# A change to a kernel

A Trainium2 kernel in raw Bass. Each change is traced through the code before it is run; then its result is given, and at the end why.

## The inputs

From the reference program:

~~~python
D_MODEL = 1024
BATCH = 1
SEQ = 512
DEPTH = 1
MIX_WIDTH = D_MODEL
GMLP_WIDTH = MIX_WIDTH // 2
RWKV_WIDTH = MIX_WIDTH - GMLP_WIDTH
HEAD_DIM = 64
GMLP_HEADS = GMLP_WIDTH // HEAD_DIM
RWKV_HEADS = RWKV_WIDTH // HEAD_DIM
CHUNK = 128
DECAY_LORA = 32
ICLR_LORA = 32
GATE_LORA = 96
RWKV_PROJ = 3 * RWKV_WIDTH + DECAY_LORA + ICLR_LORA + GATE_LORA
IN_WIDTH = 2 * GMLP_WIDTH + RWKV_PROJ
N_GROUPS = 4
EXPERTS_PER_GROUP = 8
N_EXPERTS = N_GROUPS * EXPERTS_PER_GROUP
TOP_K = 2
EXPERT_HIDDEN = 512
MOE_BLOCK = 128
RMS_EPS = 1e-6
LN_EPS = 1e-5
GN_EPS = 64e-5
DEPTH_2 = 2
PLE_DIM = 256
N_EVEN = (DEPTH_2 + 1) // 2
N_ODD = DEPTH_2 // 2
SSD_HEADS = 16
SSD_HEAD_DIM = 64
SSD_INNER = SSD_HEADS * SSD_HEAD_DIM
SSD_GROUPS = 2
SSD_HPG = SSD_HEADS // SSD_GROUPS
SSD_STATE = 128
SSD_CONV = 4
SSD_CHUNK = 128
SSD_XBC = SSD_INNER + 2 * SSD_GROUPS * SSD_STATE
SC_DIM = 1024
SC_CONV = 3
MIX_IN = SSD_INNER + SSD_XBC + SSD_HEADS + 3 * SC_DIM
MIX_OUT = SSD_INNER + SC_DIM
def setup_inputs(seed=0):
    out = dict(first_inputs(seed))
    for name, value in second_inputs(seed + 1).items():
        if name != "x":
            out[name + "_2"] = value
    return out
def setup_inputs(seed=0):
    import zlib
    import numpy as np
    out = dict(_drawn_inputs(seed))
    spreads = {}
    factors = {'ada_b': 4.974,
     'norm1_g': 3.462,
     'gmlp_ln_w': 7.621,
     'gmlp_ln_b': 29.05,
     'gmlp_bs': 3.46,
     'rwkv_w2': 6.962,
     'rwkv_a0': 2.727,
     'rwkv_k_k': 26.138,
     'rwkv_k_a': 5.449,
     'rwkv_gn_w': 27.071,
     'rwkv_gn_b': 46.335,
     'norm2_g': 3.524,
     'router_group_b': 8.0,
     'router_expert_b': 22.628,
     'ssd_conv_b_2': 8.0,
     'ssd_d_2': 4.399,
     'ssd_norm_w_2': 29.595,
     'b_qkv_2': 8.0,
     'attn_sinks_2': 8.0,
     'b_o_2': 5.052,
     'b_ple_gate_2': 8.0}
    for name, (base, spread) in spreads.items():
        noise = np.random.default_rng([zlib.crc32(name.encode()), seed]).standard_normal(out[name].shape)
        drawn = base * np.exp(spread * noise) if base else spread * noise
        out[name] = jnp.asarray(drawn.astype(out[name].dtype))
    for name, factor in factors.items():
        out[name] = (out[name] * factor).astype(out[name].dtype)
    return out
~~~

## The kernel

This version passes the check below. Parts that the changes do not touch are left out, as marked.

~~~python
from contextlib import ExitStack
import numpy as np
import concourse.bass as bass
from concourse import mybir
ALU = mybir.AluOpType
ACT = mybir.ActivationFunctionType
AX = mybir.AxisListType
F32 = mybir.dt.float32
I32 = mybir.dt.int32
F32R = mybir.dt.float32r
P = 128
SEQ = 512
D = 1024
KT = D // P
NCH = SEQ // P
HD = 64
LEVELS = 7
RAW = 4
RING = 8
UNIT = 2048
N_EXP = 32
# ... lines 22 to 32 stand in the diff
HS = FT // 2 + 1
GATE_TILES = (range(HS), range(HS, FT))
HALF_UNITS = (((0, 6), (6, 5)), ((11, 6), (17, 5)))
# ... lines 36 to 116 left out
def dense_plan():
    plan = []
    def unit(group, nk, nc, fill):
# ... lines 120 to 186 left out
FAST_NO = {u: i for i, u in enumerate(FAST)}
# ... lines 188 to 191 left out
def raw_plan():
    slot, use, before = ([None] * len(PLAN) for _ in range(3))
    last, uses = [None] * RAW, [0] * RAW
    for i, u in enumerate(LOAD_ORDER):
        g = PLAN[u][0]
        if u < FIRST_FFN:
            at = i % RAW
        else:
            first_down = g[0] == "down" and g[2:] == (1, 0)
            ways = 2 if g[0] == "gu" or (g[0] == "down" and g[2] == 0) or first_down else\
                3 if g[0] in ("down", "ple_w") else 4
            at = min(range(ways), key=lambda i: last[i])
        uses[at] += 1
        slot[u], use[u], before[u], last[at] = at, uses[at], last[at], u
    return slot, use, before
RAW_SLOT, RAW_USE, RAW_BEFORE = raw_plan()
BLOCK_KINDS = [("gu", 0), ("gu", 1), ("gu", 2), ("gu", 3), ("d", 0), ("d", 1)]
ROUND = (("gu", 0), ("gu", 2), ("d", 0), ("gu", 1), ("d", 1), ("gu", 3))
BLOCK_ORDER = [(kind, j, p - (kind == "d")) for p in range(PAIRS + 1) for kind, j in ROUND
               if 0 <= p - (kind == "d") < PAIRS]
# ... lines 212 to 218 stand in the diff
          for q in ([(*g, h) for h in range({"zv": 2, "ple_w": 4}[g[0]])] if g[0] in ("zv", "ple_w") else [g])]
GROUP_NO = {g: i for i, g in enumerate(GROUPS)}
LAST_GROUP = ("ple_g", 1, 3)
MIX_ORDER = (0, 3, 1, 2)
def aux_plan():
# ... lines 224 to 228 left out
    def two(name, d, lv):
# ... lines 230 to 254 left out
AUX_NO = {name: i for i, name in enumerate(AUX)}
# ... lines 256 to 277 left out
        self.eng, self.sem, self.n = eng, sem, 0
# ... lines 279 to 284 left out
def build(nc, x_t, params, w_dense, p_t, w_moe, out_t, stop=None):
    ctx = ExitStack()
    with ctx:
        at_byte = [SBUF_AT]
        def sb(name, cols_):
            at = at_byte[0]
            at_byte[0] += -(-cols_ * 4 // 32) * 32
            return nc.alloc_sbuf_tensor_at(name, [P, cols_], F32, offset=at)
        sem = Named(nc, ctx)
# ... lines 294 to 305 left out
        psD = ctx.enter_context(nc.psum_tensor("psD", [P, 2, 2, 512], F32))
        psA = ctx.enter_context(nc.psum_tensor("psA", [P, 4, 512], F32))
# ... lines 308 to 315 left out
        def flat(lo, n):
            return arena[:, lo:lo + n]
        def area(lo, tiles):
            return arena[:, lo:lo + tiles * SEQ].rearrange("p (k t) -> p k t", k=tiles)
        X, H, SQA, YC = area(0, 8), area(4096, 8), area(8192, 8), area(22528, 8)
# ... lines 321 to 371 left out
        def area_r(lo, tiles):
            if (lo, tiles) not in rounded:
                rounded[lo, tiles] = nc.alloc_sbuf_tensor_at(f"rounded{lo}_{tiles}", [P, tiles * SEQ], F32R,
                                                             offset=arena_at + 4 * lo)
# ... lines 376 to 426 left out
        def two_banks(name):
            at = AUX_NO[name] % 4
            assert at % 2 == 0
            return psA[:, at:at + 2, :]
        def diagonal(t, b):
            return t[32 * b:32 * b + 32].rearrange("p (j o t) -> p o j t", j=4, o=2)[:, :, :, 32 * b:32 * b + 32]
        def inverse_of(c, b):
# ... lines 434 to 450 stand in the diff
        at = [0]
        def take_small(n, *shape):
            lo = at[0]
            at[0] += n
            v = msmall[:, lo:lo + n]
            if len(shape) == 2:
                return v.rearrange("p (a b) -> p a b", a=shape[0])
            if len(shape) == 3:
                return v.rearrange("p (a b c) -> p a b c", a=shape[0], b=shape[1])
            return v
        LG, GD, GE, GV, OHG = (take_small(n, 4, n // 4) for n in (144, 16, 16, 16, 16))
        GM, GP, GS, M1, M2, E2, W1, W2, T4 = (take_small(4, 4, 1) for _ in range(9))
        SEL, D1, V8, OH1, SEL2, OH2 = (take_small(32, 4, 8) for _ in range(6))
# ... lines 464 to 473 stand in the diff
        IDT, IDV = take_small(BLOCKS + 1), take_small(BLOCKS + 1)
        BOH = take_small(8 * BLOCKS, 8, BLOCKS)
        SOH = flat(MB + 8704, 1024).rearrange("p (n t) -> p n t", n=8)
# ... lines 477 to 483 stand in the diff
        def x_tiles(b, i):
            n = KT * (P, P // 2)[i]
            return flat(16896 + 2304 * b + KT * P * i, n).rearrange("p (k t) -> p k t", k=KT)
        def h_tiles(i):
            return flat(22528 + 512 * i, (512, 256)[i]).rearrange("p (k t) -> p k t", k=4)
        def block_tile(kind, j):
            n = BLOCK_KINDS.index((kind, j))
            t = ring[:, 2 * UNIT * n:2 * UNIT * (n + 1)] if n < 4 else flat(24576 + 2 * UNIT * (n - 4), 2 * UNIT)
            return t.rearrange("p (e n) -> p e n", e=2)
# ... lines 493 to 499 left out
        gate_bank, up_bank, y_banks = psD[:, 0, 0, :], psD[:, 0, 1, :], psD[:, 1, :, :]
        x_banks, h_bank = psA[:, 0:2, :], psA[:, 2, :]
        side_bank, y_side = psA[:, 2, :], psA[:, 3, :]
        XO, SG, HO = flat(16896, 1024), HB[0], flat(22528, 512)
        FILL_BANK = {"x": psD[:, 1, :, :], "xs": psA[:, 3, :], "h": psA[:, 0, :], "hs": psA[:, 1, :]}
        def filled_in(eng, name):
            eng.wait_ge(sem("t_filled"), FILL_NO[name] + 1)
        def fill_taken(eng, name):
# ... lines 508 to 513 stand in the diff
                return FILL_BANK[what].rearrange("p b (k t) -> p (b k) t", k=4)
            if what == "h":
                return FILL_BANK[what].rearrange("p (k t) -> p k t", k=4)
            return FILL_BANK[what][:, 0:(KT if what == "xs" else 4) * 64].rearrange("p (k t) -> p k t", t=64)
        def fill_target(name):
            what, p = name
            if what[0] == "x":
                return x_tiles(p % 2, what == "xs")
            return h_tiles(what == "hs")
        def bc(ap, shape, axis):
            return ap.unsqueeze(axis).to_broadcast(shape)
        def expert_unit(e, j, tile):
            return tile, w_moe[e, j].rearrange("e p n -> p (e n)")
        def over_tile(j):
# ... lines 528 to 544 stand in the diff
            for i in range(N_FIRST, N_FIRST + 2):
                load_dense(i)
            sp_.wait_ge(sem("over_ready"), 1)
            n_over = sp_.value_load(over_i[0:1, MAX_OVER:MAX_OVER + 1], min_val=0, max_val=MAX_OVER)
            with sp_.If(n_over > 0):
                sp_.wait_ge(sem("m_used"), len(BLOCK_ORDER))
                for b in range(MAX_OVER):
                    ex = sp_.value_load(over_i[0:1, b:b + 1], min_val=0, max_val=N_EXP - 1)
                    for j in range(6):
                        if j == 4:
                            sp_.wait_ge(sem("o_gu"), b + 1)
                        dst, src = expert_unit(bass.ds(ex, 1), j, over_tile(j))
                        sp_.dma_start(dst, src).then_inc(sem("o_weights"), 16)
# ... lines 558 to 572 left out
        def scatter_side(pool, p):
            return pool.indirect_dma_start(side_rows, bass.IndirectOffsetOnAxis(ap=side_i[:, p:p + 1], axis=0),
                                           YS[1], None, bounds_check=4 * SEQ - 1, oob_is_err=False)
        def scatter(pool, e, buf):
            return pool.indirect_dma_start(pair_rows, bass.IndirectOffsetOnAxis(ap=pair_i[:, e:e + 1], axis=0),
                                           buf, None, bounds_check=2 * SEQ - 1, oob_is_err=False)
# ... lines 579 to 585 left out
        PRE2 = flat(MB + 22528, 512)
        def moe_pool(pool, step):
            partial_sum(pool, step, [SQA[:, k, :] for k in range(6)], PRE2, "sq2", 0)
# ... lines 589 to 596 stand in the diff
            step(pool.iota(DESC, [[-1, 8]], base=8, channel_multiplier=0, allow_small_or_imprecise_dtypes=True))
# ... lines 598 to 627 stand in the diff
                    pool.nop().then_inc(sem("diag"), 1)
                if p > 0:
                    scatter_pair(p - 1)
            n_over = pool.value_load(over_i[0:1, MAX_OVER:MAX_OVER + 1], min_val=0, max_val=MAX_OVER)
            with pool.If(n_over > 0):
                for b in range(MAX_OVER):
                    gather(pool, OVER + b, XG[0]).then_inc(sem("o_x"), 16)
                    pool.wait_ge(sem("o_ys"), b + 1)
                    scatter(pool, OVER + b, YS[0]).then_inc(sem("o_stored"), 16)
                    pool.wait_ge(sem("o_stored"), (b + 1) * 16)
        def moe_act(act, step, root, ahead, x_hi):
            for k in range(KT):
                act.wait_ge(sem("x_mixed"), k + 1)
                act.activation(SQA[:, k, :], X[:, k, :], ACT.Square).then_inc(sem("sq2"), 1)
# ... lines 642 to 656 left out
                    act.wait_ge(freed(n_), AUX_NO[n_] // 4 + 1)
                act.dma_start(token_rows[P * m:P * m + P, :], HT[:, m, :]).then_inc(sem("rows_out"), 16)
            def take_rows(name):
# ... lines 660 to 666 stand in the diff
                act.activation(HB[1][64:128], side_bank[0:64], ACT.Silu).then_inc(sem("silu_done"), 1)
            def y_copy(p):
                block_done(act, ("d", 1, p))
# ... lines 670 to 672 left out
                    act.wait_ge(sem("over_ready"), 1)
                act.activation(YS[0].rearrange("p (h n) -> p h n", h=2), y_banks, ACT.Copy).then_inc(sem("y_copied"), 1)
# ... lines 675 to 681 stand in the diff
                if p > 0:
# ... lines 683 to 696 stand in the diff
                    act.wait_ge(sem("o_xt"), b + 1)
                    act.activation(XO, x_banks, ACT.Copy).then_inc(sem("o_xe"), 1)
# ... lines 699 to 701 left out
                    act.activation(YS[0], y_banks, ACT.Copy).then_inc(sem("o_ys"), 1)
# ... lines 703 to 719 left out
        def moe_vector(dve, step, take, inv_sqrt, ahead, x_lo, by_token):
# ... lines 721 to 739 left out
            dve.nop().then_inc(sem("routed"), 1)
# ... lines 741 to 753 left out
            le = LG[:, :, 4:36].rearrange("p m (g e) -> p m e g", g=4)
# ... lines 755 to 759 left out
            dve.tensor_tensor(E2, M2, M1, ALU.subtract).then_inc(sem("logit_diff"), 1)
            for oh, full in ((OH1, OHA), (OH2, OHB)):
                step(dve.tensor_tensor(full, bc(OHG, [P, 4, 4, 8], 3), bc(oh, [P, 4, 4, 8], 2), ALU.mult))
            f32v = "p m g e -> p m (g e)"
            A32, B32 = OHA.rearrange(f32v), OHB.rearrange(f32v)
            step(dve.tensor_tensor(OHS, A32, B32, ALU.add))
            dve.nop().then_inc(sem("routed"), 1)
            rk = ("rank",)
            ready(dve, rk)
            inside, total = (bank(rk)[:, lo:lo + 128].rearrange("p (m e) -> p m e", m=4) for lo in (0, 128))
            for m in range(1, 4):
# ... lines 771 to 795 stand in the diff
            step(dve.tensor_tensor(BOH, bc(IOTA[:, 0:BLOCKS], [P, 8, BLOCKS], 1), bc(BLK, [P, 8, BLOCKS], 2),
                                   ALU.is_equal))
            step(dve.tensor_tensor(BOH, BOH, bc(PAIR, [P, 8, BLOCKS], 2), ALU.mult))
            for h in range(2):
# ... lines 800 to 805 stand in the diff
            step(dve.tensor_scalar(T4, E2, 1.0, None, ALU.add))
            step(dve.reciprocal(T4, T4))
            step(dve.tensor_tensor(W1, GP, T4, ALU.mult))
            step(dve.tensor_tensor(W2, W1, E2, ALU.mult))
            ix = ("idx",)
            ready(dve, ix)
            idt, idv = IDT[:, 0:BLOCKS], IDV[:, 0:BLOCKS]
            take(ix, dve.tensor_scalar(idv, bank(ix)[:, 0:BLOCKS], NONE, None, ALU.add))
            step(dve.tensor_scalar(idt, idv, float(SEQ), -float(SEQ), ALU.is_ge, ALU.mult))
# ... lines 815 to 841 stand in the diff
                if p > 0:
                    dve.wait_ge(sem("y_stored1"), 16 * p)
                dve.tensor_copy(YS[1], y_side).then_inc(sem("y_side_copied"), 1)
            def take_side_rows(name):
                filled_in(dve, name)
                dve.tensor_copy(fill_target(name), fill_source(name)).then_inc(sem(f"{name[0]}_taken"), 1)
# ... lines 848 to 864 stand in the diff
            n_over = dve.value_load(over_i[0:1, MAX_OVER:MAX_OVER + 1], min_val=0, max_val=MAX_OVER)
            with dve.If(n_over > 0):
                with dve.Fori(0, MAX_OVER) as b:
# ... lines 868 to 897 left out
        def moe_tensor(pe, aux, filled, dense, colsum, product, keep_clock, spread):
# ... lines 899 to 912 left out
            pe.wait_ge(sem("routed"), 1)
# ... lines 914 to 923 left out
            pe.wait_ge(sem("routed"), 2)
# ... lines 925 to 929 left out
            for n in range(8):
                pe.wait_ge(sem("routed"), n // 4 + 3)
# ... lines 932 to 938 left out
            def gate_up(tiles):
                for i, t in enumerate(tiles):
                    w = t.rearrange("p (k n) -> p k n", k=2)
                    for k in range(2):
                        kk_ = 2 * i + k
# ... lines 944 to 947 left out
            def down(tiles):
                for i, t in enumerate(tiles):
                    w = t.rearrange("p (k n) -> p k n", k=2)
                    for h in range(2):
                        for k in range(2):
                            kk_ = 2 * i + k
# ... lines 954 to 960 left out
            for n in range(4):
                pe.wait_ge(sem(f"aux_free{n}"), (AUX_NO[("idx",)] - n) // 4 + 1)
# ... lines 963 to 965 left out
            def fill(name):
                what, p = name
                if what[0] == "x":
                    pe.wait_ge(sem(f"xg_in{int(what == 'xs')}"), 16 * (p + 1))
                    src = XG[what == "xs"]
                    if p > 2:
                        pe.wait_ge(sem("y_copied" if what == "x" else "y_side_copied"), p - 2)
# ... lines 973 to 979 stand in the diff
                for k in range(KT if what[0] == "x" else 4):
                    rows_ = src[0:P if what in ("x", "h") else 64, P * k:P * k + P]
                    if what == "x":
                        mm = pe.transpose(FILL_BANK[what][:, k // 4, P * (k % 4):P * (k % 4) + P], rows_, ident)
                    elif what == "h":
                        mm = pe.transpose(FILL_BANK[what][:, P * k:P * k + P], rows_, ident)
                    else:
                        mm = pe.transpose(FILL_BANK[what][:, 64 * k:64 * k + 64], rows_, ident[0:64, 0:64])
                mm.then_inc(sem("t_filled"), 1)
            def four_groups(bank_, rows, weights, start, stop_):
                for g in range(4):
                    mm = pe.matmul(bank_[32 * g:32 * g + 32], rows(g), weights(g), start=start, stop=stop_)
                return mm
            def gate_up_block(j, p):
                pe.wait_ge(sem(f"m_in_gu{j}"), 16 * (p + 1))
                w = block_tile("gu", j).rearrange("p e (k n) -> p e k n", k=2)
                main, side = x_tiles(p % 2, 0), x_tiles(p % 2, 1)
# ... lines 997 to 1023 stand in the diff
                w = block_tile("d", i).rearrange("p e (k n) -> p e k n", k=2)
# ... lines 1025 to 1045 stand in the diff
            fill(("xs", 0))
# ... lines 1047 to 1053 stand in the diff
                    down_block(0, p - 1)
                gate_up_block(1, p)
                if p > 0:
# ... lines 1057 to 1067 stand in the diff
                with pe.Fori(0, MAX_OVER) as b:
                    pe.wait_ge(sem("o_x"), (b + 1) * 16)
                    x_rows(None, 0, "o_xt")
# ... lines 1071 to 1205 left out
        def second_pool(pool, step):
# ... lines 1207 to 1231 left out
            step(pool.affine_select(out=BAND[:, P:2 * P], in_=BAND[:, P:2 * P], compare_op=ALU.is_ge, fill=NEG,
                                    base=0, pattern=[[-1, P]], channel_multiplier=1))
# ... lines 1234 to 1238 left out
        def second_act(act, step, root, ahead, x_hi):
# ... lines 1240 to 1331 left out
            def layer_norm(n, root_done=lambda: None, part_done=lambda k: None):
                for k in range(KT):
                    act.wait_ge(sem("ln_c"), KT * n + k + 1)
                    act.activation(SQ2K[:, k, :], X[:, k, :], ACT.Square).then_inc(sem("ln_sq"), 1)
# ... lines 1336 to 1339 left out
                def add_bias(k):
                    part_ready(act, (("gu", "ple")[n % 2], layer), k)
                    act.activation(X[:, k, :], X[:, k, :], ACT.Identity, bias=bias[k]).then_inc(sem("ln_x"), 1)
# ... lines 1343 to 1350 left out
            for layer in range(2):
# ... lines 1352 to 1424 left out
                def plain_silu(j):
                    group_ready(act, ("gu", layer, j))
                    act.activation(SGT[j], dbank(("gu", layer, j))[:, 0, :], ACT.Silu).then_inc(sem("ffn_silu"), 1)
# ... lines 1428 to 1503 left out
        def second_vector(dve, step, take, inv_sqrt, ahead, x_lo, by_token):
# ... lines 1505 to 1537 left out
            def softplus_end(x, s_, s2, q_):
# ... lines 1539 to 1548 left out
                last = acs.rearrange("h (c t) -> h c t", c=4)[:, :, P - 1]
# ... lines 1550 to 1614 left out
            for c in (1, 2):
                for g in range(2):
                    n_ = ("stt", c, g)
                    hs_ = slice(512 * g, 512 * g + 512)
                    if c == 1:
                        first = ("stt", 0, g)
                        dve.wait_ge(freed(first), AUX_NO[first] // 4 + 1)
# ... lines 1622 to 1682 left out
            def layer_norm(n):
# ... lines 1684 to 1698 left out
                for k in range(KT + 1):
# ... lines 1700 to 1702 left out
                    if k >= 1:
                        part_hi_ready(dve, (("gu", "ple")[n % 2], layer), k - 1)
                        dve.scalar_tensor_tensor(X_P[1][:, k - 1, :], X[:, k - 1, :],
                                                 pc(f"ln_{which}_b", 8 * layer + k - 1), X_P[0][:, k - 1, :],
                                                 ALU.add, ALU.subtract).then_inc(sem("x_lo"), 1)
# ... lines 1708 to 1729 left out
            for layer in range(2):
# ... lines 1731 to 1738 left out
                def input_sums():
# ... lines 1740 to 1742 left out
                    dve.tensor_tensor(t1, xq[0][0], xq[0][1], ALU.subtract).then_inc(sem("x_sums"), 1)
                    dve.wait_ge(sem("x_sums"), 4 * layer + 1)
                    dve.scalar_tensor_tensor(t2, t1, -1.0, xq[1][1], ALU.mult, ALU.subtract).then_inc(sem("x_sums"), 1)
                    dve.tensor_tensor(t3, xq[1][1], xq[0][1], ALU.subtract).then_inc(sem("x_sums"), 1)
                    dve.wait_ge(sem("x_sums"), 4 * layer + 2)
                    dve.scalar_tensor_tensor(t4, t2, -1.0, xq[1][0], ALU.mult, ALU.subtract).then_inc(sem("x_sums"), 1)
# ... lines 1749 to 1756 left out
                def pair_lo(s, which):
                    dve.wait_ge(sem("pair_hi"), 2 * s + which + 1)
                    hi, lo_ = (G13, G24)[which][layer]
                    dve.tensor_tensor(lo_, (S13, S24)[which], hi, ALU.subtract).then_inc(sem("pair_lo"), 1)
# ... lines 1761 to 1785 left out
                def hidden_lo(s):
# ... lines 1787 to 1789 left out
                    dve.tensor_tensor(lo_, CB[s % 2][:, 0:2, :], hi, ALU.subtract).then_inc(sem("x_lo"), 1)
# ... lines 1791 to 1913 left out
        def second_tensor(pe, aux, filled, dense, colsum, weights, product, tile_of, spread_stat, keep_clock):
# ... lines 1915 to 2038 left out
            def seven_products(s, run):
                layer, (ab, dc) = layer_of(s), fast_banks(s)
                def fast(bank_, w, i, x, start):
                    for k in range(4):
                        ws = [v[:, QUARTER * i + P * k:QUARTER * i + P * k + P] for v in w]
                        xs = [v(k) for v in x]
# ... lines 2045 to 2088 left out
            for layer in range(2):
# ... lines 2090 to 2158 left out
                for half, run in enumerate(halves_of(layer)):
# ... lines 2160 to 2163 left out
                    for j in range(4):
# ... lines 2165 to 2167 left out
                        dense(("down", layer, half, j),
                              lambda k: (HID_P[0][:, k % HS, :], HID_P[1][:, k % HS, :]),
                              at=("hid", layer) if j == 0 else None, order=lambda k, half=half: FT // 2 * half + k)
# ... lines 2171 to 2175 left out
        def finish(sp_):
            ends = (2, 4, 6, 7, 8) if stop is None else (8,)
            for i, end in enumerate(ends):
                at = slice(SEQ * ends[i - 1] if i else 0, SEQ * end)
                sp_.wait_ge(sem("result"), i + 1)
                sp_.dma_start(out_t[:, at], XF[:, at]).then_inc(sem("stored"), 16)
            sp_.wait_ge(sem("stored"), 16 * len(ends))
        @block.sync
        def _(sp_):
# ... lines 2185 to 2204 left out
            for i in LOAD_ORDER[:N_FIRST]:
# ... lines 2206 to 2211 left out
                if i == last_unit(("zu", 1)) + RAW:
                    for n, h in ((1, 0), (0, 1)):
                        at = g1_at if n == 0 else g2_at
                        sp_.wait_ge(sem("units_done"), last_unit(("zu", h)) + 1)
                        sp_.dma_start(ring[:, at:at + UNIT], w_dense[len(PLAN) + n]).then_inc(sem(f"gm{n + 1}_in"), 16)
# ... lines 2217 to 2226 left out
        def _(pool):
# ... lines 2228 to 2239 left out
            step(pool.affine_select(out=strict_u, in_=strict_u, compare_op=ALU.is_gt, fill=0.0,
                                    base=0, pattern=[[1, P]], channel_multiplier=-1))
            step(pool.affine_select(out=pair[:, 1, :], in_=pair[:, 1, :], compare_op=ALU.is_ge, fill=0.0,
                                    base=0, pattern=[[1, P]], channel_multiplier=-1))
# ... lines 2244 to 2272 left out
            pool.affine_select(out=ws, in_=ws, compare_op=ALU.is_ge, fill=0.0, base=0,
                               pattern=[[0, 8], [1, P]], channel_multiplier=-1).then_inc(sem("ws_causal"), 1)
# ... lines 2275 to 2296 left out
        def _(act):
# ... lines 2298 to 2303 left out
            def cut(n):
# ... lines 2305 to 2309 left out
                src = raw_quarters(FAST_NO[u], 1, 3) if u in FAST_NO else ring_of(u, nk, nco)
                act.activation(parts_of(u, nk, nco)[0], src, ACT.Copy).then_inc(sem("w_hi"), 1)
            ahead = Ahead(cut)
            ahead.limit = last_unit(("zu", 1))
            def x_hi(dst, src, **kw):
                act.activation(dst, src, ACT.Identity if kw else ACT.Copy, **kw).then_inc(sem("x_hi"), 1)
# ... lines 2316 to 2411 left out
            def chain_copy(name, c, dst, src):
                chain_ready(act, name, c)
                act.activation(dst, src, ACT.Copy).then_inc(sem("chain_free"), 1)
# ... lines 2415 to 2469 left out
        def _(dve):
# ... lines 2471 to 2492 left out
            def cut(n):
# ... lines 2494 to 2497 left out
                src = raw_quarters(FAST_NO[u], 1, 3) if u in FAST_NO else ring_of(u, nk, nco)
                dve.tensor_tensor(lo_, src, hi, ALU.subtract).then_inc(sem("w_lo"), 1)
            ahead = Ahead(cut)
            ahead.limit = last_unit(("zu", 1))
            def x_lo(name, k, both, src):
                part_hi_ready(dve, name, k)
                dve.tensor_tensor(both[1][:, k, :], src, both[0][:, k, :], ALU.subtract).then_inc(sem("x_lo"), 1)
# ... lines 2505 to 2538 left out
            def halves(name, h, buf, first):
                ahead.enter((name, h))
                for b in range(2):
# ... lines 2542 to 2544 left out
                    dve.scalar_tensor_tensor(buf[:, j, 1:SEQ], dbank((name, h))[:, b, 0:SEQ - 1], pc("mu_r", n),
                                             buf[:, j, 1:SEQ], ALU.mult, ALU.add).then_inc(sem("shift_b"), 1)
# ... lines 2547 to 2782 left out
            def yc_lo(k, dst, src, hi):
                part_hi_ready(dve, "yc", k)
                dve.tensor_tensor(dst, src, hi, ALU.subtract).then_inc(sem("x_lo"), 1)
# ... lines 2786 to 2812 left out
            for h in range(4):
                ahead.enter(("w_out", h))
                group_ready(dve, ("w_out", h))
                for b in range(2):
                    j = 2 * h + b
                    dve.scalar_tensor_tensor(X[:, j, :], dbank(("w_out", h))[:, b, :], mod[:, 16 + j:17 + j],
                                             X[:, j, :], ALU.mult, ALU.add).then_inc(sem("x_mixed"), 1)
# ... lines 2820 to 2829 left out
        def _(pe):
# ... lines 2831 to 2898 left out
            def modulation(c, j, unit):
# ... lines 2900 to 2903 left out
                at = PCOL["c"][0]
# ... lines 2905 to 2909 left out
            def to_column(name, row, n, last):
                out = aux(name)
                pe.wait_ge(freed(last), AUX_NO[last] // 4 + 1)
# ... lines 2913 to 3028 left out
            def hs(t, h):
# ... lines 3030 to 3238 left out
    for i, (_, nk, nco, fill) in enumerate(PLAN):
# ... lines 3240 to 3255 left out
~~~

## The check

Each version is built for the chip and then run in the instruction-level simulator with its race detector on. The run must end, and the outputs must be finite and agree with the reference within bounds. A version can fail by a data race, a semaphore race, a deadlock, NaN or inf, wrong values, a read of memory that it has not written, or a refusal by the build. The simulator fills memory that was never written with NaN and refuses most reads of bytes that still belong to an earlier tile.

## Change 1, to the kernel above

~~~diff
--- before.py
+++ after.py
@@ -22,11 +22,12 @@
 N_GRP = 4
 EPG = N_EXP // N_GRP
 HID = 512
-CAP = 96
-MAX_OVER = (2 * SEQ - 1) // CAP
-SPLIT = -(-SEQ // CAP)
 PAIRS = N_EXP // 2
 LOW_ROWS = 64
+SIDE_ROWS = 32
+SIDE_SLOTS = 4
+MAX_OVER = 2 * SEQ // (LOW_ROWS + 1)
+OVER_STEPS = -(-(SEQ - LOW_ROWS) // P)
 SBUF_AT = 16512
 FF = 2816
 FT = FF // P
@@ -212,7 +213,8 @@
 BLOCK_NO = {b: i for i, b in enumerate(BLOCK_ORDER)}
 FILL_ORDER = [("x", 0), ("xs", 0)]
 for _p in range(PAIRS + 1):
-    FILL_ORDER += [(_w, _p + 1) for _w in ("x", "xs") if _p + 1 < PAIRS] + [(_w, _p - 1) for _w in ("h", "hs") if _p > 0]
+    FILL_ORDER += [(_w, _p + 1) for _w in ("x", "xs") if _p + 1 < (PAIRS if _w == "x" else SIDE_SLOTS)]
+    FILL_ORDER += [(_w, _p - 1) for _w in ("h", "hs") if 0 <= _p - 1 < (PAIRS if _w == "h" else SIDE_SLOTS)]
 FILL_NO = {name: i for i, name in enumerate(FILL_ORDER)}
 GROUPS = [q for g in dict.fromkeys(p[0] for p in PLAN)
           if g[0] != "ada" and not (g[0] == "gu" and g[2] >= PLAIN_GU)
@@ -434,17 +436,18 @@
             return INV_T[32 * b:32 * b + 32].rearrange("p (o c j i) -> p o c j i", o=2, c=NCH, j=4)[:, :, c]
         FILLED_XI = [(32, 64, 0, 32), (96, P, 64, 96)]
         FILLED_XT = [(0, 32, 32, 64), (64, 96, 96, P), (0, 64, 64, P)]
-        SIDE, OVER = PAIRS, 2 * PAIRS
+        SIDE, OVER = PAIRS, PAIRS + SIDE_SLOTS
         BLOCKS = OVER + MAX_OVER
         X0_P = parts(14336, 27648, 8)
         token_rows = nc.dram_tensor("token_rows", (SEQ, D), F32, kind="Internal").ap()
         pair_rows = nc.dram_tensor("pair_rows", (2 * SEQ, D), F32, kind="Internal").ap()
-        ints = nc.alloc_sbuf_tensor_at("ints", [P, 136], I32, offset=at_byte[0])
+        ints = nc.alloc_sbuf_tensor_at("ints", [P, 112], I32, offset=at_byte[0])
         idx = ints[:, 0:BLOCKS]
-        over_i = ints[:, 44:56]
-        pair_i = ints[:, 56:56 + BLOCKS]
-        side_i = ints[:, 100:100 + PAIRS]
-        side_in = ints[:, 116:116 + PAIRS]
+        over_i = ints[:, 36:37 + MAX_OVER]
+        pair_i = ints[:, 52:52 + BLOCKS]
+        side_i = ints[:, 88:88 + SIDE_SLOTS]
+        side_in = ints[:, 92:92 + SIDE_SLOTS]
+        order_i = ints[:, 96:96 + PAIRS]
         MB = 8192
         HT = flat(MB, 4096).rearrange("p (m d) -> p m d", m=4)
         msmall = flat(MB + 4096, 2560)
@@ -464,10 +467,11 @@
         TMP = take_small(128, 4, 8, 4)
         OHAB = take_small(256, 2, 128)
         OHA, OHB = (OHAB[:, i, :].rearrange("p (m g e) -> p m g e", m=4, g=4) for i in range(2))
+        over_at = at[0]
         OHS, RK, QQ, TA, BASE = (take_small(128, 4, 32) for _ in range(5))
         TB = take_small(256, 2, 128)
         CNT, OVB, INC, BAS, ONE = (take_small(32) for _ in range(5))
-        ROW, BLK, EO = take_small(8), take_small(8), take_small(12)
+        ROW, BLK, EO = take_small(8), take_small(8), take_small(MAX_OVER + 1)
         DESC = take_small(8)
         EID, PAIR = take_small(32), take_small(8)
         IOTA = take_small(P)
@@ -477,7 +481,11 @@
         LGT = flat(MB + 22528, 512)
         NONE = float(4 * SEQ)
         HIGH = TMP.rearrange("p m e g -> p m (e g)")
-        HALF_E, ROW0, SIDE_V = flat(32768, 32), flat(32800, 32), flat(32832, PAIRS)
+        SLOT_E, ROW0, SIDE_V = flat(32768, 32), flat(32800, 32), flat(32832, SIDE_SLOTS)
+        KEY, KEY0, RANK, ORDER = (flat(32836 + PAIRS * i, PAIRS) for i in range(4))
+        MORE, LEFT = take_small(32), take_small(32)
+        PAIR_2 = TB.rearrange("p c n -> p (c n)").rearrange("p (a b) -> p a b", a=PAIRS)
+        OVER_LE = msmall[:, over_at:over_at + 32 * MAX_OVER].rearrange("p (b e) -> p b e", e=32)
         XG = [flat(MB + 6656 + 1024 * i, 1024) for i in range(2)]
         HB = [flat(21504 + 512 * i, 512) for i in range(2)]
         YS = [flat(12800, 1024), flat(13824, 512)]
@@ -508,6 +516,10 @@
             eng.wait_ge(sem(f"{name[0]}_taken"), name[1] + 1)
         def block_done(eng, b):
             eng.wait_ge(sem("m_used"), BLOCK_NO[b] + 1)
+        def main_count(p):
+            return p + 1 + min(p, SIDE_SLOTS)
+        def side_count(p):
+            return 2 * p + 2
         def fill_source(name):
             what, p = name
             if what == "x":
@@ -528,17 +540,24 @@
             return flat(24576 + UNIT * (j % 4), UNIT)
         def moe_sync(sp_, load_dense):
             sp_.wait_ge(sem("units_done"), N_FIRST)
+            pair_weights = w_moe.rearrange("(q e) u p n -> q e u p n", e=2)
+            pair_at = {}
             def load(kind, j, p):
-                src = w_moe[2 * p:2 * p + 2, j + 4 * (kind == "d")].rearrange("e p n -> p e n")
-                sp_.dma_start(block_tile(kind, j), src).then_inc(sem(f"m_in_{kind}{j}"), 16)
+                unit = pair_weights[0:1, :, j + 4 * (kind == "d")] if p == 0 else\
+                    pair_weights[bass.ds(pair_at[p], 1), :, j + 4 * (kind == "d")]
+                sp_.dma_start(block_tile(kind, j), unit.rearrange("q e p n -> p (q e) n"))\
+                   .then_inc(sem(f"m_in_{kind}{j}"), 16)
             for j in (0, 2, 1, 3):
                 load("gu", j, 0)
             sp_.wait_ge(sem("rows_out"), 16 * 4)
             for j in range(2):
                 load("d", j, 0)
+            sp_.wait_ge(sem("routed"), 5)
             for b in BLOCK_ORDER:
                 kind, j, p = b
                 if p + 1 < PAIRS:
+                    if b == ("gu", 0, p):
+                        pair_at[p + 1] = sp_.value_load(order_i[0:1, p + 1:p + 2], min_val=0, max_val=PAIRS - 1)
                     block_done(sp_, b)
                     load(kind, j, p + 1)
             block_done(sp_, ("gu", 1, PAIRS - 1))
@@ -589,8 +608,9 @@
             pool.wait_ge(sem("moe_start"), 1)
             step(pool.iota(PAIR, [[P, 8]], base=-int(NONE), channel_multiplier=1, allow_small_or_imprecise_dtypes=True))
             step(pool.iota(EID, [[1, 32]], base=0, channel_multiplier=0, allow_small_or_imprecise_dtypes=True))
-            step(pool.iota(HALF_E, [[1, PAIRS], [0, 2]], base=0, channel_multiplier=0,
+            step(pool.iota(KEY0, [[-1, PAIRS]], base=PAIRS - 1, channel_multiplier=0,
                            allow_small_or_imprecise_dtypes=True))
+            step(pool.memset(KEY0[:, 0:1], float(4 * SEQ * PAIRS)))
             step(pool.iota(ROW0, [[0, PAIRS], [LOW_ROWS, 2]], base=0, channel_multiplier=0,
                            allow_small_or_imprecise_dtypes=True))
             step(pool.iota(IOTA, [[1, P]], base=0, channel_multiplier=0, allow_small_or_imprecise_dtypes=True))
@@ -598,30 +618,34 @@
             step(pool.memset(ONE, 1.0))
             step(pool.memset(BASE, 0.0))
             pool.nop().then_inc(sem("moe_consts"), 1)
-            pool.wait_ge(sem("routed"), 5)
+            pool.wait_ge(sem("routed"), 6)
             pool.wait_ge(sem("rows_out"), 16 * 4)
             def gather_pair(p):
                 if p > 0:
                     filled_in(pool, ("x", p - 1))
                 gather(pool, p, XG[0]).then_inc(sem("xg_in0"), 16)
+                if p >= SIDE_SLOTS:
+                    return
                 if p > 0:
                     filled_in(pool, ("xs", p - 1))
                 else:
-                    pool.wait_ge(sem("routed"), 6)
+                    pool.wait_ge(sem("routed"), 7)
                 gather_side(pool, p).then_inc(sem("xg_in1"), 16)
             def scatter_pair(p):
                 pool.wait_ge(sem("y_copied"), p + 1)
                 scatter(pool, p, YS[0]).then_inc(sem("y_stored0"), 16)
+                if p >= SIDE_SLOTS:
+                    return
                 pool.wait_ge(sem("y_side_copied"), p + 1)
                 scatter_side(pool, p).then_inc(sem("y_stored1"), 16)
             gather_pair(0)
             gather_pair(1)
-            pool.wait_ge(sem("routed"), 7)
+            pool.wait_ge(sem("routed"), 8)
             for p in range(PAIRS + 1):
                 if p + 2 < PAIRS:
                     gather_pair(p + 2)
                 elif p + 2 == PAIRS:
-                    filled_in(pool, ("xs", PAIRS - 1))
+                    filled_in(pool, ("x", PAIRS - 1))
                     for n in range(8):
                         w = (W1, W2)[n // 4].rearrange("p m a -> p (m a)")[:, n % 4:n % 4 + 1]
                         step(pool.tensor_scalar(DIAG[n], ident, w, None, ALU.mult))
@@ -660,7 +684,7 @@
                 filled_in(act, name)
                 act.activation(fill_target(name), fill_source(name), ACT.Copy).then_inc(sem(f"{name[0]}_taken"), 1)
             def silu(p):
-                act.wait_ge(sem("gu_done"), 2 * p + 1)
+                act.wait_ge(sem("gu_done"), main_count(p))
                 act.activation(HB[0], gate_bank, ACT.Silu).then_inc(sem("silu_done"), 1)
             def side_silu(p):
                 block_done(act, ("gu", 3, p))
@@ -675,7 +699,7 @@
             act.wait_ge(sem("rows_out"), 16 * 4)
             take_rows(("x", 0))
             for p in range(PAIRS):
-                if p > 0:
+                if 0 <= p - 1 < SIDE_SLOTS:
                     side_silu(p - 1)
                 if p + 1 < PAIRS:
                     take_rows(("x", p + 1))
@@ -683,14 +707,13 @@
                     take_rows(("h", p - 1))
                     y_copy(p - 1)
                 silu(p)
-            side_silu(PAIRS - 1)
             take_rows(("h", PAIRS - 1))
             ahead.limit = len(PLAN)
             ahead(N_FIRST)
             y_copy(PAIRS - 1)
             ahead(N_FIRST + 1)
             for i in range(2):
-                act.wait_ge(sem(f"y_stored{i}"), 16 * PAIRS)
+                act.wait_ge(sem(f"y_stored{i}"), 16 * (PAIRS, SIDE_SLOTS)[i])
             n_over = act.value_load(over_i[0:1, MAX_OVER:MAX_OVER + 1], min_val=0, max_val=MAX_OVER)
             with act.If(n_over > 0):
                 with act.Fori(0, MAX_OVER) as b:
@@ -771,25 +794,38 @@
                 step(dve.tensor_tensor(BASE[:, m, :], BASE[:, m - 1, :], total[:, m - 1, :], ALU.add))
             step(dve.tensor_tensor(CNT, BASE[:, 3, :], total[:, 3, :], ALU.add))
             take(rk, dve.tensor_tensor(RK, BASE, inside, ALU.add))
-            step(dve.tensor_scalar(OVB, CNT, float(CAP), None, ALU.is_gt))
-            for n in range(2, SPLIT):
-                step(dve.scalar_tensor_tensor(OVB, CNT, float(n * CAP), OVB, ALU.is_gt, ALU.add))
+            two = CNT.rearrange("p (q o) -> p q o", o=2)
+            step(dve.tensor_tensor(KEY, two[:, :, 0], two[:, :, 1], ALU.max))
+            step(dve.scalar_tensor_tensor(KEY, KEY, float(PAIRS), KEY0, ALU.mult, ALU.add))
+            step(dve.tensor_tensor(PAIR_2, bc(KEY, [P, PAIRS, PAIRS], 1), bc(KEY, [P, PAIRS, PAIRS], 2), ALU.is_gt))
+            step(dve.tensor_reduce(RANK, PAIR_2, AX.X, ALU.add))
+            step(dve.tensor_copy(SLOT_E.rearrange("p (q o) -> p q o", o=2), bc(RANK, [P, PAIRS, 2], 2)))
+            step(dve.tensor_scalar(MORE, SLOT_E, float(SIDE_SLOTS), float(SIDE_ROWS), ALU.is_lt, ALU.mult))
+            step(dve.scalar_tensor_tensor(LEFT, CNT, -float(LOW_ROWS), MORE, ALU.add, ALU.subtract))
+            step(dve.tensor_scalar(OVB, LEFT, 0.0, None, ALU.is_gt))
+            for n in range(1, OVER_STEPS):
+                step(dve.scalar_tensor_tensor(OVB, LEFT, float(n * P), OVB, ALU.is_gt, ALU.add))
             step(dve.tensor_tensor_scan(INC, ONE, OVB, 0.0, ALU.mult, ALU.add))
             step(dve.tensor_tensor(BAS, INC, OVB, ALU.subtract))
-            step(dve.scalar_tensor_tensor(BAS, HALF_E, -1.0, BAS, ALU.mult, ALU.add))
+            step(dve.scalar_tensor_tensor(BAS, SLOT_E, -1.0, BAS, ALU.mult, ALU.add))
             step(dve.tensor_scalar(BAS, BAS, float(OVER - 1 - SIDE), None, ALU.add))
-            step(dve.tensor_scalar(QQ, RK, float(CAP), None, ALU.is_ge))
-            for n in range(2, SPLIT):
-                step(dve.scalar_tensor_tensor(QQ, RK, float(n * CAP), QQ, ALU.is_ge, ALU.add))
+            step(dve.tensor_scalar(HIGH, RK, float(LOW_ROWS), None, ALU.is_ge))
+            step(dve.scalar_tensor_tensor(BASE, HIGH, -float(LOW_ROWS), bc(ROW0, [P, 4, 32], 1), ALU.mult, ALU.add))
+            step(dve.tensor_scalar(MORE, MORE, float(LOW_ROWS), None, ALU.add))
+            step(dve.tensor_tensor(OHS, RK, bc(MORE, [P, 4, 32], 1), ALU.subtract))
+            step(dve.tensor_scalar(QQ, OHS, 0.0, None, ALU.is_ge))
+            for n in range(1, OVER_STEPS):
+                step(dve.scalar_tensor_tensor(QQ, OHS, float(n * P), QQ, ALU.is_ge, ALU.add))
             step(dve.tensor_tensor(TA, QQ, bc(BAS, [P, 4, 32], 1), ALU.add))
             step(dve.scalar_tensor_tensor(TA, QQ, 0.0, TA, ALU.is_gt, ALU.mult))
-            step(dve.tensor_scalar(HIGH, RK, float(LOW_ROWS), None, ALU.is_ge))
             step(dve.scalar_tensor_tensor(TA, HIGH, float(SIDE), TA, ALU.mult, ALU.add))
-            step(dve.tensor_tensor(TA, TA, bc(HALF_E, [P, 4, 32], 1), ALU.add))
-            step(dve.scalar_tensor_tensor(BASE, HIGH, -float(LOW_ROWS), bc(ROW0, [P, 4, 32], 1), ALU.mult, ALU.add))
-            step(dve.scalar_tensor_tensor(BASE, QQ, 0.0, BASE, ALU.is_equal, ALU.mult))
-            step(dve.scalar_tensor_tensor(RK, QQ, -float(CAP), RK, ALU.mult, ALU.add))
+            step(dve.tensor_tensor(TA, TA, bc(SLOT_E, [P, 4, 32], 1), ALU.add))
             step(dve.tensor_tensor(RK, RK, BASE, ALU.add))
+            step(dve.scalar_tensor_tensor(RK, QQ, 0.0, RK, ALU.is_equal, ALU.mult))
+            step(dve.scalar_tensor_tensor(OHS, QQ, -float(P), OHS, ALU.mult, ALU.add))
+            step(dve.tensor_scalar(OHS, OHS, float(P), None, ALU.add))
+            step(dve.scalar_tensor_tensor(OHS, QQ, 0.0, OHS, ALU.is_gt, ALU.mult))
+            step(dve.tensor_tensor(RK, RK, OHS, ALU.add))
             for value, chosen in ((TA, BLK), (RK, ROW)):
                 step(dve.tensor_tensor(TB, OHAB, bc(value.rearrange("p m e -> p (m e)"), [P, 2, P], 1), ALU.mult))
                 step(dve.tensor_reduce(chosen, TB.rearrange("p c (m e) -> p (c m) e", m=4), AX.X, ALU.add))
@@ -800,6 +836,11 @@
                 hs_ = slice(4 * h, 4 * h + 4)
                 dve.tensor_tensor(SOH[:, hs_, :], bc(IOTA, [P, 4, P], 1), bc(ROW[:, hs_], [P, 4, P], 2), ALU.is_equal)\
                    .then_inc(sem("routed"), 1)
+            step(dve.tensor_tensor(PAIR_2, bc(RANK, [P, PAIRS, PAIRS], 1), bc(EID[:, 0:PAIRS], [P, PAIRS, PAIRS], 2),
+                                   ALU.is_equal))
+            step(dve.tensor_tensor(PAIR_2, PAIR_2, bc(EID[:, 0:PAIRS], [P, PAIRS, PAIRS], 1), ALU.mult))
+            step(dve.tensor_reduce(ORDER, PAIR_2, AX.X, ALU.add))
+            dve.tensor_copy(order_i, ORDER).then_inc(sem("routed"), 1)
             dve.wait_ge(sem("logit_exp"), 2)
             step(dve.tensor_reduce(GS, GE, AX.X, ALU.add))
             step(dve.reciprocal(GP, GS))
@@ -815,27 +856,29 @@
             step(dve.tensor_tensor(idx, idt, idv, ALU.add))
             step(dve.tensor_copy(pair_i, idv))
             dve.nop().then_inc(sem("routed"), 1)
-            dve.tensor_copy(side_in[0:32], idx[0:32, SIDE:SIDE + PAIRS])
-            dve.tensor_copy(side_in[32:64], idx[64:96, SIDE:SIDE + PAIRS]).then_inc(sem("routed"), 1)
+            dve.tensor_copy(side_in[0:32], idx[0:32, SIDE:SIDE + SIDE_SLOTS])
+            dve.tensor_copy(side_in[32:64], idx[64:96, SIDE:SIDE + SIDE_SLOTS]).then_inc(sem("routed"), 1)
             for q in range(4):
                 at_q = slice(32 * (q - q % 2), 32 * (q - q % 2) + 32)
-                step(dve.tensor_scalar(SIDE_V[32 * q:32 * q + 32], idv[at_q, SIDE:SIDE + PAIRS], 2.0, float(q % 2),
+                step(dve.tensor_scalar(SIDE_V[32 * q:32 * q + 32], idv[at_q, SIDE:SIDE + SIDE_SLOTS], 2.0, float(q % 2),
                                        ALU.mult, ALU.add))
             dve.tensor_copy(side_i, SIDE_V).then_inc(sem("routed"), 1)
             def overflow_blocks():
-                le = BOH.rearrange("p c n -> p (c n)")[:, 0:32 * MAX_OVER].rearrange("p (b e) -> p b e", e=32)
-                step(dve.tensor_tensor(le, bc(INC, [P, MAX_OVER, 32], 1), bc(EID[:, 0:MAX_OVER], [P, MAX_OVER, 32], 2),
+                step(dve.tensor_tensor(OVER_LE, bc(INC, [P, MAX_OVER, 32], 1), bc(EID[:, 0:MAX_OVER], [P, MAX_OVER, 32], 2),
                                        ALU.is_le))
-                step(dve.tensor_reduce(EO[:, 0:MAX_OVER], le, AX.X, ALU.add))
+                step(dve.tensor_reduce(EO[:, 0:MAX_OVER], OVER_LE, AX.X, ALU.add))
                 step(dve.tensor_scalar(EO[:, 0:MAX_OVER], EO[:, 0:MAX_OVER], float(N_EXP - 1), None, ALU.min))
                 step(dve.tensor_copy(EO[:, MAX_OVER:MAX_OVER + 1], INC[:, 31:32]))
                 dve.tensor_copy(over_i[:, 0:MAX_OVER + 1], EO[:, 0:MAX_OVER + 1]).then_inc(sem("over_ready"), 1)
             def hidden_rows(p):
-                dve.wait_ge(sem("gu_done"), 2 * p + 2)
-                dve.wait_ge(sem("silu_done"), 2 * p + 1)
+                if p < SIDE_SLOTS:
+                    dve.wait_ge(sem("gu_done"), side_count(p))
+                else:
+                    block_done(dve, ("gu", 3, p))
+                dve.wait_ge(sem("silu_done"), main_count(p))
                 dve.tensor_tensor(HB[0], HB[0], up_bank, ALU.mult).then_inc(sem("h_done"), 1)
             def side_hidden(p):
-                dve.wait_ge(sem("silu_done"), 2 * p + 2)
+                dve.wait_ge(sem("silu_done"), side_count(p))
                 dve.tensor_tensor(HB[1][0:64], HB[1][64:128], side_bank[64:128], ALU.mult).then_inc(sem("h_done"), 1)
             def y_side_copy(p):
                 block_done(dve, ("d", 1, p))
@@ -848,17 +891,14 @@
             overflow_blocks()
             take_side_rows(("xs", 0))
             for p in range(PAIRS):
-                if p > 0:
+                if 0 <= p - 1 < SIDE_SLOTS:
                     side_hidden(p - 1)
-                if p + 1 < PAIRS:
+                if p + 1 < SIDE_SLOTS:
                     take_side_rows(("xs", p + 1))
-                if p > 0:
+                if 0 <= p - 1 < SIDE_SLOTS:
                     take_side_rows(("hs", p - 1))
                     y_side_copy(p - 1)
                 hidden_rows(p)
-            side_hidden(PAIRS - 1)
-            take_side_rows(("hs", PAIRS - 1))
-            y_side_copy(PAIRS - 1)
             ahead.limit = len(PLAN)
             ahead(N_FIRST + 1)
             dve.wait_ge(sem("over_ready"), 1)
@@ -973,7 +1013,7 @@
                     if p > 0:
                         fill_taken(pe, (what, p - 1))
                 else:
-                    pe.wait_ge(sem("h_done"), 2 * p + 1 + (what == "hs"))
+                    pe.wait_ge(sem("h_done"), main_count(p) if what == "h" else side_count(p))
                     src = HB[what == "hs"]
                     if p > 0:
                         fill_taken(pe, (what, p - 1))
@@ -997,27 +1037,29 @@
                 first, last = j == 0, j == 3
                 if first:
                     fill_taken(pe, ("x", p))
-                    fill_taken(pe, ("xs", p))
                 if first and p > 0:
-                    pe.wait_ge(sem("silu_done"), 2 * p - 1)
+                    pe.wait_ge(sem("silu_done"), main_count(p - 1))
                 for k in range(2):
                     mm = four_groups(gate_bank, lambda g: main[:, 2 * j + k, 32 * g:32 * g + 32],
                                      lambda g: w[:, g // 2, k, 0:HID], first and k == 0, last and k == 1)
                 if last:
                     mm.then_inc(sem("gu_done"), 1)
                 if first and p > 0:
-                    pe.wait_ge(sem("h_done"), 2 * p - 1)
+                    pe.wait_ge(sem("h_done"), main_count(p - 1))
                 for k in range(2):
                     mm = four_groups(up_bank, lambda g: main[:, 2 * j + k, 32 * g:32 * g + 32],
                                      lambda g: w[:, g // 2, k, HID:2 * HID], first and k == 0, last and k == 1)
-                if last:
-                    mm.then_inc(sem("gu_done"), 1)
-                if first and p > 0:
-                    pe.wait_ge(sem("h_done"), 2 * p)
-                for k in range(2):
-                    mm = four_groups(side_bank, lambda g: side[:, 2 * j + k, 32 * (g % 2):32 * (g % 2) + 32],
-                                     lambda g: w[:, g % 2, k, HID * (g // 2):HID * (g // 2) + HID],
-                                     first and k == 0, last and k == 1)
+                if p < SIDE_SLOTS:
+                    if last:
+                        mm.then_inc(sem("gu_done"), 1)
+                    if first:
+                        fill_taken(pe, ("xs", p))
+                    if first and p > 0:
+                        pe.wait_ge(sem("h_done"), side_count(p - 1))
+                    for k in range(2):
+                        mm = four_groups(side_bank, lambda g: side[:, 2 * j + k, 32 * (g % 2):32 * (g % 2) + 32],
+                                         lambda g: w[:, g % 2, k, HID * (g // 2):HID * (g // 2) + HID],
+                                         first and k == 0, last and k == 1)
                 mm.then_inc(sem("m_used"), 1)
             def down_block(i, p):
                 pe.wait_ge(sem(f"m_in_d{i}"), 16 * (p + 1))
@@ -1025,21 +1067,25 @@
                 main, side = h_tiles(0), h_tiles(1)
                 if i == 0:
                     fill_taken(pe, ("h", p))
-                    fill_taken(pe, ("hs", p))
+                    if p < SIDE_SLOTS:
+                        fill_taken(pe, ("hs", p))
                     if p + 2 < PAIRS:
                         fill_taken(pe, ("x", p + 2))
+                    if p + 2 < SIDE_SLOTS:
                         fill_taken(pe, ("xs", p + 2))
                     if p > 0:
                         pe.wait_ge(sem("y_copied"), p)
+                    if 0 < p < SIDE_SLOTS:
                         pe.wait_ge(sem("y_side_copied"), p)
                 for k in range(2):
                     kk_ = 2 * i + k
                     for n in range(2):
-                        four_groups(y_banks[:, n, :], lambda g: main[:, kk_, 32 * g:32 * g + 32],
-                                    lambda g: w[:, g // 2, k, 512 * n:512 * n + 512], kk_ == 0, kk_ == 3)
-                    mm = four_groups(y_side, lambda g: side[:, kk_, 32 * (g // 2):32 * (g // 2) + 32],
-                                     lambda g: w[:, g // 2, k, 512 * (g % 2):512 * (g % 2) + 512],
-                                     kk_ == 0, kk_ == 3)
+                        mm = four_groups(y_banks[:, n, :], lambda g: main[:, kk_, 32 * g:32 * g + 32],
+                                         lambda g: w[:, g // 2, k, 512 * n:512 * n + 512], kk_ == 0, kk_ == 3)
+                    if p < SIDE_SLOTS:
+                        mm = four_groups(y_side, lambda g: side[:, kk_, 32 * (g // 2):32 * (g // 2) + 32],
+                                         lambda g: w[:, g // 2, k, 512 * (g % 2):512 * (g % 2) + 512],
+                                         kk_ == 0, kk_ == 3)
                 mm.then_inc(sem("m_used"), 1)
             keep_clock(y_banks[:, 0, :], 5)
             fill(("x", 0))
@@ -1047,7 +1093,7 @@
             for p in range(PAIRS):
                 gate_up_block(0, p)
                 for what, q in (("x", p + 1), ("xs", p + 1), ("h", p - 1), ("hs", p - 1)):
-                    if 0 <= q < PAIRS:
+                    if 0 <= q < (PAIRS if what in ("x", "h") else SIDE_SLOTS):
                         fill((what, q))
                 gate_up_block(2, p)
                 if p > 0:
@@ -1057,11 +1103,10 @@
                     down_block(1, p - 1)
                 gate_up_block(3, p)
             fill(("h", PAIRS - 1))
-            fill(("hs", PAIRS - 1))
             for j in range(2):
                 down_block(j, PAIRS - 1)
             pe.wait_ge(sem("y_copied"), PAIRS)
-            pe.wait_ge(sem("y_side_copied"), PAIRS)
+            pe.wait_ge(sem("y_side_copied"), SIDE_SLOTS)
             pe.wait_ge(sem("over_ready"), 1)
             n_over = pe.value_load(over_i[0:1, MAX_OVER:MAX_OVER + 1], min_val=0, max_val=MAX_OVER)
             with pe.If(n_over > 0):
~~~

### Trace

1. Hunks in order.
- Constants: `CAP` and `SPLIT` go. With SEQ 512 and LOW_ROWS 64, `MAX_OVER` = 1024 // 65 = 15, `OVER_STEPS` = ceil(448/128) = 4, `SIDE_SLOTS` = 4.
- `FILL_ORDER`: xs and hs only for slots 0 to 3.
- `OVER` = 20, `BLOCKS` = 35; `ints` is cut to 112 columns and gains `order_i`.
- Small tiles: `EO` becomes 16; `SLOT_E`, `KEY`, `KEY0`, `RANK`, `ORDER`, `MORE`, `LEFT`; `PAIR_2` over `TB`; `OVER_LE` over `OHS` and what follows.
- `main_count`, `side_count`: expected values of `gu_done`, `silu_done`, `h_done`.
- Sync: pair weights loaded through a register read from `order_i`, after `routed` 5.
- Pool: `KEY0` constants; `routed` waits up by one; side gathers and scatters for four slots.
- Act: side Silu for four slots, `y_stored1` wait of 64.
- Vector: rank of pairs, new row and block arithmetic, `order_i`, new loop and tail.
- Tensor: side products only for p < 4, changed waits.

2. Integer layout: idx 0:35, over_i 36:52, pair_i 52:87, side_i 88:92, side_in 92:96, order_i 96:112. No overlap, and the end is exactly 112. The overflow count sits at over_i column 15, inside 16 columns.

3. Small space. The `take_small` sum: 208 + 36 + 192 + 128 + 256 = 820 = `over_at`; five tiles of 128 reach 1460; `TB` 1716; five of 32 1876; ROW, BLK, EO 1908; DESC 1916; EID, PAIR 1956; IOTA 2084; IDT, IDV 2156; BOH (8 × 35) 2436; MORE, LEFT 2500. The tile holds 2560. `flat` use now ends at 32836 + 64 = 32900, against 32848 before; the arena's size and any tenant there are left out.

4. Does `OVER_LE` destroy something live? It covers 820 to 1300: OHS, RK, QQ and part of TA. `overflow_blocks()` runs after their reductions, and reads INC (1780) and EID (1916), both outside. YS[0] at 12800 is msmall offset 512 to 1536, so it overlaps `OVER_LE`; a `y_copy` line, `act.wait_ge(sem("over_ready"), 1)`, orders Act after the block (its condition is left out). YS[1], at msmall offset 1536 to 2048, does not overlap `OVER_LE`. No conflict shown.

5. Ranking. `PAIR_2[a,b]` = KEY[b] > KEY[a], summed over b: number of larger keys. Keys are 16·max + (15 − q), distinct; pair 0 gets 32768 in place of its 15, above the largest other key of 16·512 + 15 − 1 = 8206. So slot 0 is always pair 0, which agrees with `pair_weights[0:1...]` when p is 0. All values are exact in fp32. `KEY0` is written by Pool before `moe_consts`; BASE, written by the same prefix, is read even earlier by Vector. The wait itself is left out.

6. The inverse: `PAIR_2[a,b]` = (RANK[b] == a)·b gives ORDER[a], the pair at slot a. TB's last reader, the ROW reduction, is a finished `step`. `order_i` is copied after a `step` and increments `routed`.

7. Rows, tried with count 230. Slot 2: MORE 32, LEFT 134, OVB 2. Rank 10: HIGH 0, QQ 0, BLK = slot, row 10 + 64·(e%2). Rank 70: HIGH 1, OHS −26, QQ 0, BLK = 16 + 2, row 6 or 70, which `side_in` takes from partitions 0:32 and 64:96. Rank 100: OHS 4, QQ 1, BLK = 1 + prefix − 2 + 3 + 16 + 2 = 20 + prefix, row 4 − 128 + 128 = 4. Rank 229: QQ 2, OHS 133, row 5, block 21 + prefix. In slot 7 MORE is 0, so rank 64 has QQ 1 and never reaches a side column. BAS and MORE are changed only after LEFT uses 32·flag. At least 65 rows stand behind every overflow block (a second needs 193), so 15 suffices. Correct.

8. `routed` totals: 1, 2, SOH 3 and 4, order_i 5, idx and pair_i 6, side_in 7, side_i 8. Pool waits 6, 7, 8; the Tensor waits reach 4; Sync waits 5. All increments shown come from Vector. Other waits in left-out lines cannot be checked.

9. Sync loop. At ("gu",0,0) pair_at[1] is loaded, then gu0 of slot 1. The round goes on gu2, d0 of p − 1, gu1, d1, gu3. At p = 1, ("d",0,0) loads d0 of slot 1 with pair_at[1], set one round earlier. Last: gu0 at 14 sets pair_at[15]; d of 14 uses it; at 15 nothing is loaded. The rearranged `(q e)` has q of size 1, so it merges. Does the extra `routed` wait close a cycle? The first six loads are already issued and routing uses none of the later ones. Fifteen more register loads join fifteen overflow ones; register capacity is not stated.

10. Counts. Vector per trip p: side_hidden(p−1), takes, hidden_rows(p). `h_done` goes main0 1, side0 2, main1 3, ..., main3 7, side3 8, main4 9, main5 10. `main_count` gives 1, 3, 5, 7, 9, 10, and main15 is 20; `side_count` 2, 4, 6, 8. Act's `silu_done` has the same order. `gu_done`: gate and up for p < 4 reach 8, then gate only, so gate 4 is 9. For p ≥ 4 Vector waits `block_done(("gu", 3, p))`, signalled by the last up product. The Trainium skill, TensorE page, says matmuls complete in program order, so that one increment covers them.

11. Fills. Tensor issues x0, xs0, then x(p+1), xs(p+1), h(p−1), hs(p−1), limited at 16 or 4, and h15 at the end: exactly `FILL_ORDER`. Trip 4: gate waits silu_done 7, up h_done 7; x5, h3 and hs3 (h_done 8) are filled; d0 of 3 waits hs3, x5, y_copied 3 and y_side_copied 3. Vector provides side_hidden(3), hs3, then y_side_copy(3) after d1 of 3. No cycle.

12. PSUM banks. y_side and the xs fill share psA bank 3: xs(3) waits y_side_copied 1, and down 1 waits xs(3) taken. side_bank is rewritten only after h_done 2p. Gate, up and side are separate banks. Moving `fill_taken(("xs", p))` to just before the side products still precedes their read. In `down_block`, `mm` is bound to the last main product when p ≥ 4, and to the side product otherwise, so `m_used` stays the final one.

13. Pool: XG[1] is last gathered for slot 3. `filled_in(pool, ("x", PAIRS - 1))` comes after xs3 in fill order, so both XG buffers are read before DIAG is written. y_stored1 reaches 64 and Act waits 64.

14. Vector's tail no longer waits for d1 of 15 before `ahead(N_FIRST + 1)`. Can the low parts hit memory still read by down 15? Low parts subtract Act's high parts. Act begins its first cut after h15 is filled, which Tensor issues after gu3 of 15, and calls `ahead(N_FIRST + 1)` only after `y_copy(15)`. The wait and destinations inside `cut` are left out; no printed line shows a collision. In the overflow path the removed Vector waits matter little, since Tensor waits y_copied 16 and y_side_copied 4.

15. Weighing: arithmetic, counters, fill order and bank reuse close. The riskiest new access is the register-selected weight load; `sp_.wait_ge(sem("routed"), 5)` closes it. Residual doubt lies in the left-out arena size, the registers and the earlier `ahead`. A pass is forecast.

Verdict before the run: it passes the check (chance of passing: 81 in 100).

### Result

The version passed the check. It also gave the right result on a Trainium2 chip.

## Why change 1 passed

A near version deadlocked:

~~~text
DeadlockException: Deadlock detected!
simulate(): machine quiescent with 6 timeline(s) still parked — deadlock:
  Core 0: DVE waits for PE, PE waits for DVE.
  The program has branches, so an instruction said to be still to come may never run.
  Core 0: DVE is stuck at I-6202 (EventSemaphore, just before kernel.py:879): m_used (Sem119) is 35 and must be >= 40. PE I-11888 (Matmult, kernel.py:1031) would add 1, but comes 20 instructions after I-11867, where PE is stuck; 60 more instructions would add to it.
[cut]
~~~

From that version to this one:

~~~diff
--- before.py
+++ after.py
@@ -1014,5 +1014,5 @@
                         fill_taken(pe, (what, p - 1))
                 else:
-                    pe.wait_ge(sem("h_done"), 2 * p + 1 + (what == "hs"))
+                    pe.wait_ge(sem("h_done"), main_count(p) if what == "h" else side_count(p))
                     src = HB[what == "hs"]
                     if p > 0:
~~~

The place where it could most easily have broken is the count of `h_done` that Tensor waits for before it transposes a main hidden tile. Vector adds one per main tile, and one per side tile only for slots 0 to 3: main 3 makes 7, side 3 makes 8, main 4 makes 9, main 5 makes 10. The passing line waits `main_count(p) if what == "h" else side_count(p)`, and `p + 1 + min(p, SIDE_SLOTS)` gives the same numbers.

The near version kept `2 * p + 1 + (what == "hs")`. Up to slot 4 this agrees (9), but `fill(("h", 5))` asks for 11 where only 10 exist. The eleventh increment is `hidden_rows(6)`, which waits `block_done(dve, ("gu", 3, p))` for slot 6.

The blocks number four in round 0 and six in each of rounds 1 to 6, so that wait is 4 + 6·6 = 40, the message's "must be >= 40". Tensor had finished round 5 (34 blocks) and `gate_up_block(0, 6)`, hence "m_used (Sem119) is 35", and its next fills include ("h", 5). Vector's wait is in the message. The lines on Tensor's wait at I-11867 are cut, but the message says "PE waits for DVE", and from the end of `gate_up_block(0, 6)` to the next `m_used` increment the `h_done` wait of `fill(("h", 5))` is the only printed wait that Vector satisfies; it is also the only line that differs from the version that passed.

The rule comes from the code: a wait must count the increments actually issued. The run also gave the right result on a Trainium2 chip.

The trace in hindsight. The forecast was right. Step 10 decided it: it counted `h_done` to 9 and 10 for slots 4 and 5, with `main_count` equal. It did not set those numbers beside the wait inside `fill`; step 11 tried only trip 4, where ("h", 3) needs 7, a value the old formula also gives, so the first differing fill, ("h", 5) in trip 6, was untested. The last step named the register-selected weight load as riskiest, while the near version broke on the count.

The result settles for this version the doubts left open on arena size, Sync's registers and the earlier `ahead(N_FIRST + 1)`. Steps 3, 4, 5, 8, 13 and 14 rested partly on left-out lines.

To carry over. When a change makes some iterations skip an increment of a shared semaphore, recompute every wait on it, and try the first iteration at which the old and the new formula differ (here slot 5, not slot 4).
